# A change to a kernel

A Trainium2 kernel in raw Bass. Each change is traced through the code before it is run; then its result is given, and at the end why.

## The inputs

From the reference program:

~~~python
D_MODEL = 1024
BATCH = 1
SEQ = 256
DEPTH = 2
DEC_BATCH = 1
DEC_SEQ = 256
PAST_LEN = 128
HEAD_DIM = 64
N_Q_HEADS = 8
N_KV_HEADS = 2
Q_PER_KV = N_Q_HEADS // N_KV_HEADS
ATTN_WIDTH = N_Q_HEADS * HEAD_DIM
KV_WIDTH = N_KV_HEADS * HEAD_DIM
WINDOW = 128
ATTN_BLOCK = 128
KEY_SPAN = ATTN_BLOCK + 2 * WINDOW
ROPE_THETA = 10000.0
SSD_HEADS = 16
SSD_HEAD_DIM = 64
SSD_WIDTH = SSD_HEADS * SSD_HEAD_DIM
SSD_GROUPS = 2
SSD_HEADS_PER_GROUP = SSD_HEADS // SSD_GROUPS
SSD_STATE = 128
SSD_CONV = 5
SSD_CHUNK = 128
XBC_WIDTH = SSD_WIDTH + 2 * SSD_GROUPS * SSD_STATE
MIX_WIDTH = ATTN_WIDTH + SSD_WIDTH
IN_PROJ_WIDTH = ATTN_WIDTH + 2 * KV_WIDTH + SSD_WIDTH + XBC_WIDTH + 2 * SSD_HEADS
D_FF = 2816
FFN_CONV = 3
DEEPNORM_ALPHA = (2 * DEPTH) ** 0.25
DEEPNORM_BETA = (8 * DEPTH) ** -0.25
EPS = 1e-5
MASK_VALUE = -1e30
kernel_name = "hymba_style_bidir_ssd_swa_encoder"
_drawn_inputs = setup_inputs
def setup_inputs(seed: int = 0) -> dict:
    key = jax.random.key(seed)
    ks = jax.random.split(key, 24)
    f32 = jnp.float32
    nrm = lambda k, shape: jax.random.normal(k, shape, dtype=f32)
    dt0 = jnp.exp(jax.random.uniform(ks[9], (DEPTH, 2, SSD_HEADS), dtype=f32,
                                     minval=math.log(1e-3), maxval=math.log(1e-1)))
    return {
        "x_prompt": nrm(ks[0], (BATCH, SEQ, D_MODEL)),
        "x_sample": nrm(ks[1], (DEC_BATCH, DEC_SEQ, D_MODEL)),
        "ln_in_g": 1.0 + 0.02 * nrm(ks[2], (D_MODEL,)),
        "ln_in_b": 0.02 * nrm(ks[3], (D_MODEL,)),
        "w_in": nrm(ks[4], (DEPTH, D_MODEL, IN_PROJ_WIDTH)) * D_MODEL ** -0.5,
        "attn_sink": 0.5 * nrm(ks[5], (DEPTH, N_Q_HEADS)),
        "ssd_conv_w": nrm(ks[6], (DEPTH, SSD_CONV, XBC_WIDTH)) * SSD_CONV ** -0.5,
        "ssd_conv_b": 0.02 * nrm(ks[7], (DEPTH, XBC_WIDTH)),
        "ssd_a_log": jnp.log(jax.random.uniform(ks[8], (DEPTH, 2, SSD_HEADS), dtype=f32, minval=1.0, maxval=16.0)),
        "ssd_dt_bias": dt0 + jnp.log(-jnp.expm1(-dt0)),
        "ssd_d": 1.0 + 0.02 * nrm(ks[10], (DEPTH, SSD_HEADS)),
        "ssd_norm_g": 1.0 + 0.02 * nrm(ks[11], (DEPTH, SSD_WIDTH)),
        "w_out": nrm(ks[12], (DEPTH, MIX_WIDTH, D_MODEL)) * (MIX_WIDTH ** -0.5 * DEEPNORM_BETA),
        "ln1_g": 1.0 + 0.02 * nrm(ks[13], (DEPTH, D_MODEL)),
        "ln1_b": 0.02 * nrm(ks[14], (DEPTH, D_MODEL)),
        "w_up": nrm(ks[15], (DEPTH, D_MODEL, 2 * D_FF)) * D_MODEL ** -0.5,
        "ffn_conv_w": nrm(ks[16], (DEPTH, FFN_CONV, D_FF)) * FFN_CONV ** -0.5,
        "ffn_conv_b": 0.02 * nrm(ks[17], (DEPTH, D_FF)),
        "w_down": nrm(ks[18], (DEPTH, D_FF, D_MODEL)) * (D_FF ** -0.5 * DEEPNORM_BETA),
        "ln2_g": 1.0 + 0.02 * nrm(ks[19], (DEPTH, D_MODEL)),
        "ln2_b": 0.02 * nrm(ks[20], (DEPTH, D_MODEL)),
    }
def setup_inputs(seed=0):
    import zlib
    import numpy as np
    out = dict(_drawn_inputs(seed))
    spreads = {}
    factors = {'attn_sink': 8.0,
     'ssd_conv_b': 4.431,
     'ssd_d': 8.0,
     'ssd_norm_g': 6.741,
     'ffn_conv_b': 8.0}
    for name, (base, spread) in spreads.items():
        noise = np.random.default_rng([zlib.crc32(name.encode()), seed]).standard_normal(out[name].shape)
        drawn = base * np.exp(spread * noise) if base else spread * noise
        out[name] = __import__('jax').numpy.asarray(drawn.astype(out[name].dtype))
    for name, factor in factors.items():
        out[name] = (out[name] * factor).astype(out[name].dtype)
    return out
~~~

## The kernel

This version passes the check below. Parts that the changes do not touch are left out, as marked.

~~~python
from contextlib import ExitStack
import functools
import numpy as np
import concourse.bass as bass
from concourse import mybir
F32 = mybir.dt.float32
F32R = mybir.dt.float32r
ALU = mybir.AluOpType
ACT = mybir.ActivationFunctionType
AX_X = mybir.AxisListType.X
P = 128
DEPTH, D_MODEL, SEQ, NSEQ = 2, 1024, 256, 2
TOK = NSEQ * SEQ
BLK = 128
NBLK = TOK // BLK
HEAD = 64
QPK = 4
SSD_HEADS, SSD_WIDTH, STATE = 16, 1024, 128
HPG = 8
D_FF = 2816
CT = D_MODEL // P
FT = D_FF // P
ALPHA = (2 * DEPTH) ** 0.25
EPS = 1e-5
MASK = -1e30
SCALE = HEAD ** -0.5
U_DT = 0
U_K, U_V, U_Q = 1, 2, 3
U_CONV = 7
N_CONV = 12
U_Z = U_CONV + N_CONV
U_OUT = 27
N_OUT = 12
U_UP = U_OUT + N_OUT
U_DOWN = U_UP + 2 * FT
UNITS = U_DOWN + FT
RING = 5
AHEAD = RING - 1
BY_DMA = range(11, 31)
SQ = 32
LAST = 3
FINAL = 4
PM = {}
PF = {}
def _columns(table, widths):
    at = 0
    for name, w in widths:
        table[name] = (at, at + w)
        at += w
    return at
PM_W = _columns(PM, [("conv_w", N_CONV * 5), ("conv_b", N_CONV), ("norm_g", CT), ("sink", 8),
                     ("a_log", 32), ("dt_bias", 32), ("d_col", CT)])
PF_W = _columns(PF, [("conv_w", FT * 3), ("conv_b", FT), ("ln1_g", CT), ("ln1_b", CT),
                     ("ln2_g", CT), ("ln2_b", CT)])
CN = {}
CN_W = _columns(CN, [("ident", P), ("eps", 1), ("ln_g", CT), ("ln_b", CT), ("upper", P), ("lower", P), ("after", P),
                     ("before", P), ("cos", SEQ), ("sin", SEQ),
                     ("delta", HPG), ("neg_low", 1), ("is_a", 1), ("is_b", 1), ("a_of", 2), ("b_of", 2), ("cap_fwd", P), ("cap_bwd", P), ("fold", 32)])
PAIRS = [(g, t) for g in range(2) for t in range(NBLK)]
PRODS = [(i, kind) for i in range(len(PAIRS)) for kind in ("fwd", "bwd", "off")]
CN_HEAD = CN["upper"][0]
ATTN = [(t, m) for t in range(NBLK) for m in range(2)]
A0 = 8
AV_AT = {A0 + 4: 0, A0 + 6: 1, A0 + 8: 2, A0 + 9: 3}
CB_AT = {13: 0, 15: 2}
TOP = float(np.finfo(np.float32).max)
# ... lines 67 to 168 left out
SCHED = mixer_schedule()
FIRST_BANK = 2
PAIR_BANK = (2, 0, 4, 6)
TP_BANKS = ((2, 3, 0, 1), (4, 5, 6, 7))
NORMS = 2 * DEPTH + 1
def unit_bank(n):
    return FIRST_BANK + n if n < 2 else n % 2
def trunk(nc, x_in, units, pm_d, pf_d, cn_d, gb_d, h_d, y_d):
    ctx = ExitStack()
    with ctx:
        def sb(name, shape, dt=F32):
            return ctx.enter_context(nc.sbuf_tensor(name, shape, dt))
        def sem(name):
            return ctx.enter_context(nc.semaphore(name))
        STEP = 2048
        sb("to_step", [P, -(-nc.sbuf_base // STEP) * STEP - nc.sbuf_base], mybir.dt.uint8)
        raw = sb("raw", [P, RING, 1024])
        wlo = nc.alloc_sbuf_tensor_at("wlo", [P, RING, 1024], F32R, offset=nc.sbuf_base - RING * 4096)
        whi = sb("whi", [P, RING, 1024], F32R)
        hhi = sb("hhi", [P, CT, TOK], F32R)
        hlo = sb("hlo", [P, CT, TOK], F32R)
        KB = 1024
        ARENA_KB = 106
# ... lines 192 to 198 left out
        st = sb("st", [P, NBLK, 4])
# ... lines 200 to 207 left out
        def at(name, kb, shape, dtype=F32, start=None):
            return nc.alloc_sbuf_tensor_at(name, shape, dtype, offset=(base if start is None else start) + int(kb * KB))
        hb = at("hb", 0, [P, NBLK, D_MODEL], start=base_h)
# ... lines 211 to 253 left out
        ps = ctx.enter_context(nc.psum_tensor("ps", [P, 8, 512], F32))
        def f(view):
            return view.bitcast(F32)
        def cst(name, lo=0, hi=None):
            a, b = CN[name]
            return cn[:, a + lo:(b if hi is None else a + hi)]
        def pmc(name, lo=0, hi=None):
            a, b = PM[name]
            return pm[:, a + lo:(b if hi is None else a + hi)]
# ... lines 263 to 265 left out
        pm_loaded, pf_loaded = sem("pm_loaded"), sem("pf_loaded")
        raw_loaded = [sem(f"raw_loaded{k}") for k in range(RING)]
        unit_hi, unit_split, unit_used = sem("unit_hi"), sem("unit_split"), sem("unit_used")
        y_stored = sem("y_stored")
        link = sem("dve_link")
# ... lines 271 to 286 left out
        as_const, as_full, as_max = sem("as_const"), sem("as_full"), sem("as_max")
        as_exp, as_den, as_norm = sem("as_exp"), sem("as_den"), sem("as_norm")
        pt_done, ah_done, al_done = sem("pt_done"), sem("ah_done"), sem("al_done")
        rms_sq, rms_pair, rms_mm, rms_std = sem("rms_sq"), sem("rms_pair"), sem("rms_mm"), sem("rms_std")
        rms_high, rms_low = sem("rms_high"), sem("rms_low")
        ssd_normed, sh_done, sl_done = sem("ssd_normed"), sem("sh_done"), sem("sl_done")
        acc_done, ln_sum, ln_mu, ln_var = sem("acc_done"), sem("ln_sum"), sem("ln_mu"), sem("ln_var")
        ln_std, ln_rstd, ln_normed = sem("ln_std"), sem("ln_rstd"), sem("ln_normed")
        ln_table, ln_half = sem("ln_table"), sem("ln_half")
        tp_full, fm_even, fm_odd, ln_hi = sem("tp_full"), sem("fm_even"), sem("fm_odd"), sem("ln_hi")
        h_spilled, h_loaded, gb_loaded, affined = sem("h_spilled"), sem("h_loaded"), sem("gb_loaded"), sem("affined")
        y_scaled, y_ready = sem("y_scaled"), sem("y_ready")
        low_minus = sem("low_minus")
        low_added = [sem(f"low_added{k}") for k in range(RING)]
        h_low, h_lows, entry_low = sem("h_low"), sem("h_lows"), sem("entry_low")
        entry_cols, entry_tp = sem("entry_cols"), sem("entry_tp")
        glu_center, glu_taps, glu_silu = sem("glu_center"), sem("glu_taps"), sem("glu_silu")
        glu_done, glu_hi, glu_ready = sem("glu_done"), sem("glu_hi"), sem("glu_ready")
        aux_use, aux_free, aux_counted = {}, [], {}
        def take(use, free, counted, key, releases, counts=True):
            use[key] = len(free)
            free.append(releases)
            if counts:
                counted[key] = len(counted) + 1
        n_t = 0
        for what, i in SCHED:
            aux = lambda key, rel, c=True: take(aux_use, aux_free, aux_counted, key, rel, c)
            if what == "DTT":
                aux(("DTT", 0), [(dtx_done, 1, 1)])
            elif what == "AA":
                aux(("AA", 0), [(own_split, 1, 1)])
# ... lines 318 to 333 left out
        AUX_N = len(aux_counted)
        def aux_bank(key):
            return 6 + aux_use[key] % 2
        def wait_aux_free(eng, L, key):
            n = aux_use[key] - 2
            if n >= 0:
                for s, per, count in aux_free[n]:
                    eng.wait_ge(s, L * per + count)
        def wait_aux_full(eng, L, key):
            eng.wait_ge(aux_full, L * AUX_N + aux_counted[key])
        def unit(L, n):
            return L * UNITS + n
        def by_dma(m):
            return m < DEPTH * UNITS and m % UNITS in BY_DMA
        def splits(m):
            return sum(not by_dma(n) for n in range(m))
        def adds(m):
            return sum(by_dma(n) for n in range(m))
        def wait_split(eng, m):
            if by_dma(m):
                eng.wait_ge(low_added[m % RING], 16 * sum(by_dma(n) and n % RING == m % RING for n in range(m + 1)))
            else:
                eng.wait_ge(unit_split, splits(m + 1))
        def wait_high(eng, idx, s, j):
            eng.wait_ge(ln_hi, (idx * NSEQ + s) * 4 + j + 1)
        def wait_low(eng, idx, s, j):
            if idx == 0 and s == 0:
                eng.wait_ge(entry_low, j + 1)
            elif idx == 0:
                eng.wait_ge(h_low, j + 1)
            elif j < 2:
                eng.wait_ge(h_low, (idx * NSEQ + s) * 2 + j + 1)
            else:
                eng.wait_ge(h_lows, ((idx - 1) * NSEQ + s) * 2 + j - 1)
        def summed(idx, t):
            return idx * NBLK + max(idx - 1, 0) + t + 1 + (1 if idx and t == NBLK - 1 else 0)
        def transposed(s, c):
            return ps[:, TP_BANKS[s][c // 2], (c % 2) * SEQ:(c % 2 + 1) * SEQ]
        def pair_of(x, s, j):
            return x[:, 2 * j:2 * j + 2, token_cols(s)]
        def dt_raw(m):
            return raw[:, m % RING, 0:CT * 32].rearrange("p (c n) -> p c n", n=32)
        def dt_part(w, m, low):
            return w[:, m % RING, :].rearrange("p (c n) -> p c n", n=P)[:, :, 32 * low:32 * low + 32]
        def token_cols(s):
            return slice(s * SEQ, (s + 1) * SEQ)
        def norm_columns(idx):
            if idx == 0:
                return cst("ln_g"), cst("ln_b")
            which = "ln1" if idx % 2 else "ln2"
            (g0, g1), (b0, b1) = PF[which + "_g"], PF[which + "_b"]
            return pf[:, g0:g1], pf[:, b0:b1]
        block = ctx.enter_context(nc.Block())
        @block.sync
        def _(sp_eng):
            def load(m):
                if m >= RING:
                    sp_eng.wait_ge(unit_used, m - RING + 1)
                if m % UNITS == U_DT:
                    sp_eng.dma_start(raw[:, m % RING, 0:CT * 32], units[m][:, 0:CT * 32]).then_inc(raw_loaded[m % RING], 16)
                else:
                    sp_eng.dma_start(raw[:, m % RING, :], units[m]).then_inc(raw_loaded[m % RING], 16)
            def load_gb(idx):
                sp_eng.dma_start(gb[:], gb_d[idx].unsqueeze(0).broadcast_to((P, 2, D_MODEL))).then_inc(gb_loaded, 16)
            for t in range(2):
                sp_eng.dma_start(hb[:, t, :], x_in[t]).then_inc(x_loaded[t], 16)
            sp_eng.dma_start(cn[:, 0:CN_HEAD], cn_d[:, 0:CN_HEAD]).then_inc(cn_head, 16)
            load(0)
            load(1)
            for t in range(2, NBLK):
                sp_eng.dma_start(hb[:, t, :], x_in[t]).then_inc(x_loaded[t], 16)
            load(2)
            sp_eng.dma_start(cn[:, CN_HEAD:CN_W], cn_d[:, CN_HEAD:CN_W]).then_inc(cn_loaded, 16)
            for m in range(3, RING):
                load(m)
            for L in range(DEPTH):
                for n in range(UNITS):
# ... lines 411 to 419 left out
                    if n == RING + 3:
                        sp_eng.wait_ge(ln_normed, L * 2 * NBLK + NBLK)
                        sp_eng.dma_start(h_d, hb[:]).then_inc(h_spilled, 16)
                    if n == U_CONV + RING:
                        sp_eng.wait_ge(v_done, L + 1)
# ... lines 425 to 435 left out
            for t in range(NBLK):
                for half in range(2):
                    cols = slice(half * 512, (half + 1) * 512)
                    sp_eng.wait_ge(y_ready, 2 * t + half + 1)
                    sp_eng.dma_start(y_d[t][:, cols], hb[:, t, cols]).then_inc(y_stored, 16)
            sp_eng.wait_ge(y_stored, NBLK * 2 * 16)
        @block.gpsimd
        def _(pool):
            def lows(idx):
                for s in range(NSEQ):
                    first = idx == 0 and s == 0
                    for j in () if idx == 0 and s else range(4) if first else (2, 3):
                        pool.wait_ge(ln_hi, (idx * NSEQ + s) * 4 + j + 1)
                        nc.gpsimd.tensor_tensor(pair_of(hlo, s, j), hfm[:, 2 * j:2 * j + 2, :], f(pair_of(hhi, s, j)),
                                                ALU.subtract).then_inc(entry_low if first else h_lows, 1)
            nc.gpsimd.memset(avg[:], 1.0 / D_MODEL).then_inc(avg_set, 1)
            for L in range(DEPTH):
                if L:
                    wait_low(pool, 2 * L, 1, 1)
                    wait_low(pool, 2 * L, 1, 3)
                else:
                    pool.wait_ge(x_loaded[1], 16)
                pool.dma_start(pm[:], pm_d[L]).then_inc(pm_loaded, 16)
                pool.dma_start(pf[:], pf_d[L]).then_inc(pf_loaded, 16)
                if L == 0:
                    lows(0)
                    pool.wait_ge(ln_normed, NBLK)
                nc.gpsimd.memset(ln_dt[:, :, :, 1, :], 0.0).then_inc(ln_zeroed, 1)
                nc.gpsimd.memset(la_sides[:, 512:528], 0.0).then_inc(ln_zeroed, 1)
                nc.gpsimd.memset(f(off_w[:]), 0.0).then_inc(off_zeroed, 1)
                pool.wait_ge(pm_loaded, L * 16 + 16)
                for what, i in SCHED:
                    if what in ("S", "SH") and by_dma(unit(L, i - 1)):
                        m = unit(L, i - 1)
                        pool.wait_ge(low_minus, adds(m + 1))
                        pool.dma_start(wlo[:, m % RING, :], units[m], accum_op=ALU.add).then_inc(low_added[m % RING], 16)
                    elif what == "AN":
                        pool.wait_ge(as_den, L * 8 + i + 1)
                        for kt in range(2):
                            keys = sc[i % 2][:, :, kt * P:(kt + 1) * P]
                            nc.gpsimd.tensor_tensor(keys, keys, ast[:, i % 2, 5, :].unsqueeze(2).broadcast_to((P, QPK, P)),
                                                    ALU.mult).then_inc(as_norm, 1)
                    elif what == "XS":
                        if i == 8:
                            pool.wait_ge(cb_done, L * 8 + 8)
                        pool.wait_ge(silu_done, L * N_CONV + i + 1)
                        c = i - 4
                        nc.gpsimd.tensor_tensor(x_d[c // 4][:, c % 4, :], xsc[:, i % 2, :],
                                                pmc("d_col", c, c + 1).broadcast_to((P, TOK)), ALU.mult).then_inc(xd_done, 1)
                    elif what == "MV":
                        if i == 0:
                            pool.wait_ge(cum_done, L + 1)
                            pool.wait_ge(as_full, L * 8 + 8)
                        elif i == 2:
                            pool.wait_ge(pt_done, L * 8 + 7)
                        elif i == 3:
                            pool.wait_ge(pt_done, L * 8 + 8)
                        nc.gpsimd.tensor_tensor(heads[i][:],
                                                cum_a[:, i * P:(i + 1) * P].unsqueeze(1).broadcast_to((P, HPG, P)),
                                                cst("delta").unsqueeze(2).broadcast_to((P, HPG, P)),
                                                ALU.mult).then_inc(heads_done, 1)
                lows(2 * L + 1)
                if L < DEPTH - 1:
                    lows(2 * L + 2)
        @block.scalar
        def _(act):
            A = nc.scalar.activation
            def split(m):
                if m < DEPTH * UNITS:
                    act.wait_ge(raw_loaded[m % RING], (m // RING) * 16 + 16)
                    if m % UNITS == U_DT:
                        A(dt_part(whi, m, 0), dt_raw(m), ACT.Copy).then_inc(unit_hi, 1)
                    else:
                        A(whi[:, m % RING, :], raw[:, m % RING, :], ACT.Copy).then_inc(unit_hi, 1)
                    if by_dma(m):
                        act.wait_ge(unit_hi, m + 1)
                        A(wlo[:, m % RING, :], f(whi[:, m % RING, :]), ACT.Copy, scale=-1.0).then_inc(low_minus, 1)
            def squares(idx, t):
                act.wait_ge(ln_mu, (idx - 1) * NBLK + t + 1)
                A(junk[:], hb[:, t, :], ACT.Square, bias=st[:, t, 1:2], accum_out=st[:, t, 2:3]).then_inc(ln_var, 1)
                act.wait_ge(ln_var, (idx - 1) * NBLK + t + 1)
                A(st[:, t, 3:4], st[:, t, 2:3], ACT.Sqrt, scale=1.0 / D_MODEL, bias=cst("eps")).then_inc(ln_std, 1)
            def root_first(t):
                act.wait_ge(ln_sum, t + 1)
                A(st[:, t, 3:4], st[:, t, 2:3], ACT.Sqrt, bias=cst("eps")).then_inc(ln_std, 1)
            def wide(idx, s, j):
                gam, bet = norm_columns(idx)
# ... lines 523 to 530 left out
                for c in (2 * j, 2 * j + 1):
                    A(hfm[:, c, :], transposed(s, c), ACT.Identity, scale=gam[:, c:c + 1],
                      bias=bet[:, c:c + 1]).then_inc(fm_odd, 1)
            def high(idx, s, j):
                if j % 2:
                    act.wait_ge(fm_odd, (idx * NSEQ + s) * 4 + j + 1)
                else:
                    act.wait_ge(fm_even, (idx * NSEQ + s) * 4 + j + 2)
                A(pair_of(hhi, s, j), hfm[:, 2 * j:2 * j + 2, :], ACT.Copy).then_inc(ln_hi, 1)
            def highs(idx, s):
                wide(idx, s, 1)
                high(idx, s, 0)
                high(idx, s, 1)
                high(idx, s, 2)
                wide(idx, s, 3)
                high(idx, s, 3)
            def layer_norm(idx, first):
# ... lines 548 to 551 left out
                high(idx, 0, 1)
                squares(idx, 2)
                high(idx, 0, 2)
                wide(idx, 0, 3)
                high(idx, 0, 3)
                squares(idx, 3)
                split(first + 2)
                highs(idx, 1)
                split(first + 3)
            def root_table():
                A(spare[:], cst("eps"), ACT.Sqrt).then_inc(ln_table, 1)
            act.wait_ge(cn_head, 16)
            root_table()
            root_first(0)
            root_first(1)
            split(0)
            split(1)
            highs(0, 0)
            root_first(2)
            split(2)
            root_first(3)
            highs(0, 1)
            split(3)
            act.wait_ge(cn_loaded, 16)
            act.wait_ge(avg_set, 1)
            A(avg_r[:], avg[:], ACT.Copy).then_inc(as_const, 1)
            for L in range(DEPTH):
                act.wait_ge(pm_loaded, L * 16 + 16)
                for what, i in SCHED:
                    if what in ("S", "SH"):
                        split(unit(L, i))
                    elif what == "E" and i == U_DT:
                        act.wait_ge(unit_used, L * UNITS + i + 1)
                        A(zt[0:64, :], ps[0:64, unit_bank(i), :], ACT.Copy).then_inc(dt_copied, 1)
                    elif what == "E" and U_CONV <= i < U_Z:
                        j = i - U_CONV
# ... lines 588 to 590 left out
                        elif j == 0:
                            act.wait_ge(h_spilled, L * 16 + 16)
                        A(cv[:, j % 2, :], ps[:, i % 2, :], ACT.Identity, scale=pmc("conv_w", 5 * j + 2, 5 * j + 3),
                          bias=pmc("conv_b", j, j + 1)).then_inc(conv_center, 1)
                    elif what == "E" and i < U_Z:
                        m = i - U_K
                        act.wait_ge(unit_used, L * UNITS + i + 1)
                        if i != U_V:
# ... lines 599 to 601 left out
                            for q in range(4):
                                A(ropet[n % 2][32 * q:32 * q + 32, :], ps[32 * (q ^ 1):32 * (q ^ 1) + 32, unit_bank(i), :],
                                  ACT.Copy).then_inc(rope_swapped, 1)
                        else:
                            wait_aux_full(act, L, ("DTT", 0))
                        dst = zt[:] if i == U_V else qk[:, 4 if i == U_K else i - U_Q, :]
                        A(dst, ps[:, unit_bank(i), :], ACT.Copy).then_inc(proj_copied, 1)
                    elif what == "E":
                        c = i - U_Z
                        act.wait_ge(unit_used, L * UNITS + i + 1)
                        if c >= 1:
                            act.wait_ge(zs_done, L * CT + c)
                        A(zt[:], ps[:, i % 2, :], ACT.Tanh, scale=0.5).then_inc(tanh_done, 1)
                    elif what == "SILU":
                        act.wait_ge(conv_taps, L * 4 * N_CONV + 4 * i + 4)
# ... lines 617 to 621 left out
                        dst = bc[:, i, :] if i < 4 else xsc[:, i % 2, :]
                        A(dst, cv[:, i % 2, :], ACT.Tanh, scale=0.5).then_inc(conv_tanh, 1)
                    elif what == "SP":
                        act.wait_ge(dt_abs, L + 1)
                        A(sp[:, 2, :], sp[:, 1, :], ACT.Exp, scale=-1.0).then_inc(dt_exp, 1)
                        A(neg_a[:], pmc("a_log"), ACT.Exp).then_inc(dt_exp, 1)
                    elif what == "SP2":
                        act.wait_ge(dt_floor, L + 1)
                        A(sp[:, 2, :], sp[:, 4, :], ACT.Ln).then_inc(dt_log, 1)
                    elif what == "SM":
                        wait_aux_full(act, L, ("AA", 0))
                        A(own_hi[:], ps[:, aux_bank(("AA", 0)), :], ACT.Copy).then_inc(own_high, 1)
                        wait_aux_full(act, L, ("AO", 0))
                        for d in range(2):
                            rows = slice(d * 64, d * 64 + 64)
                            src = ps[rows, aux_bank(("AO", 0)), :].rearrange("p (a b s) -> p a b s", b=2, s=P)[:, :, d, :]
                            A(off_hi[rows, :, :], src, ACT.Copy).then_inc(off_high, 1)
                    elif what == "T":
                        wait_aux_full(act, L, ("T", i))
                        A(xs_tm[:, :, (i - 4) * P:(i - 3) * P], ps[:, aux_bank(("T", i)), :].rearrange("p (t c) -> p t c", c=P),
                          ACT.Copy, scale=0.5).then_inc(t_evac, 1)
                    elif what == "CB":
                        wait_aux_full(act, L, (what, i))
                        src = ps[:, aux_bank((what, i)), :].rearrange("p (g b q) -> p g b q", g=2, q=P)
                        for own in (True, False):
                            t = i if own else i ^ 1
                            A(cb[:, 0 if own else 1, 2 * t:2 * t + 2, :], src[:, :, t % 2, :], ACT.Copy,
                              scale=0.25).then_inc(cb_done, 1)
                    elif what == "VT":
                        wait_aux_full(act, L, ("VT", 0))
                        A(v_tm[:], ps[:, aux_bank(("VT", 0)), :].rearrange("p (t c) -> p t c", c=P),
                          ACT.Copy).then_inc(v_done, 1)
                    elif what == "SE":
                        i, kind = PRODS[i]
# ... lines 656 to 675 left out
                    elif what == "AV":
                        wait_aux_full(act, L, ("AV", i))
                        A(ahi[:, 0:QPK, i * BLK:(i + 1) * BLK].rearrange("p j (a q) -> p a j q", q=SQ),
                          ps[:, 4:8, 0:QPK * SQ].rearrange("p a (j q) -> p a j q", q=SQ), ACT.Copy).then_inc(ah_done, 1)
                    elif what == "SQ":
                        act.wait_ge(gated, L * 8 + (4 if i < 4 else 8))
# ... lines 682 to 684 left out
                    elif what == "RS":
                        act.wait_ge(rms_pair, L * 7 + 7)
                        A(rms_hi[:], rms_sum[0][:], ACT.Copy).then_inc(rms_high, 1)
                    elif what == "RMS":
                        act.wait_ge(rms_mm, L + 1)
                        A(std[:], ps[:, aux_bank(("RS", 0)), :], ACT.Sqrt, bias=cst("eps")).then_inc(rms_std, 1)
                    elif what == "RN":
                        act.wait_ge(ssd_normed, L * CT + i + 1)
                        A(ahi[:, QPK + i, :], zs[:, i, :], ACT.Copy).then_inc(sh_done, 1)
                act.wait_ge(pf_loaded, L * 16 + 16)
                layer_norm(2 * L + 1, unit(L, U_UP))
                def glu(k):
# ... lines 697 to 700 left out
                    A(gcv[:], ps[:, bank, :], ACT.Identity, scale=pf[:, k * 3 + w0 + 1:k * 3 + w0 + 2],
                      bias=pf[:, k + v0:k + v0 + 1]).then_inc(glu_center, 1)
                    split(unit(L, n + AHEAD))
                    act.wait_ge(glu_taps, (L * FT + k + 1) * 2)
                    if L * FT + k:
                        act.wait_ge(glu_done, L * FT + k)
                    A(gsg[:], gcv[:], ACT.Silu).then_inc(glu_silu, 1)
                    split(unit(L, n + 1 + AHEAD))
                    act.wait_ge(glu_done, L * FT + k + 1)
                    A(uhi[:, k, :], guf[:], ACT.Copy).then_inc(glu_hi, 1)
                for k in range(FT):
                    glu(k)
                act.wait_ge(ln_table, L + 1)
                root_table()
                for n in range(U_DOWN, UNITS - LAST + 1):
                    split(unit(L, n + AHEAD))
                if L < DEPTH - 1:
                    layer_norm(2 * L + 2, unit(L, UNITS))
# ... lines 719 to 722 left out
        def _(pe):
            mm = nc.tensor.matmul
            def three(out, slot, cols, xhi, xlo, start, stop):
                mm(out, whi[:, slot, cols], xhi, start=start, stop=False)
                mm(out, whi[:, slot, cols], xlo, start=False, stop=False)
                return mm(out, wlo[:, slot, cols], xhi, start=False, stop=stop)
            def by_columns(slot, bank, between=None):
                for c in range(CT):
                    if between and c == CT // 2:
                        between()
                    last = three(ps[:, bank, :], slot, slice(c * P, (c + 1) * P), hhi[:, c, :], hlo[:, c, :],
                                 c == 0, c == CT - 1)
                last.then_inc(unit_used, 1)
# ... lines 736 to 752 left out
            def mixed(L, i):
                pe.wait_ge(silu_done, L * N_CONV + 4)
                wait_aux_free(pe, L, ("CB", i))
                for g in range(2):
                    last = mm(ps[:, aux_bank(("CB", i)), g * SEQ:(g + 1) * SEQ], bc[:, g, i * BLK:(i + 1) * BLK],
                              bc[:, 2 + g, i // 2 * SEQ:(i // 2 + 1) * SEQ], start=True, stop=True)
                last.then_inc(aux_full, 1)
            def keep_warm(n, bank):
                for _ in range(n):
                    mm(ps[:, bank, 0:P], avg[:], avg[:], start=True, stop=True)
            def part(idx, used, n, s, kind, tiles):
                slot, bank = (used + n) % RING, (FIRST_BANK, FIRST_BANK + 1, 0)[n]
                for c in tiles:
                    x = (hlo if kind == "hi lo" else hhi)[:, c, token_cols(s)]
                    w = (wlo if kind == "lo hi" else whi)[:, slot, c * P:(c + 1) * P]
                    out = ps[:, bank, token_cols(s)]
                    if n == 0 and idx % 2 == 0:
                        out, w = ps[0:64, bank, token_cols(s)], whi[:, slot, c * P:c * P + 64]
                    stop = c == CT - 1 and kind == ("hi lo" if n == 0 and idx % 2 == 0 else "lo hi")
                    last = mm(out, w, x, start=c == 0 and kind == "hi hi", stop=stop, skip_group_check=True)
                    if s and stop:
                        last.then_inc(unit_used, 1)
            def entry_units():
                pe.wait_ge(unit_split, 1)
                for j in range(2):
                    wait_high(pe, 0, 0, j)
                    part(0, 0, 0, 0, "hi hi", (2 * j, 2 * j + 1))
                pe.wait_ge(unit_hi, 2)
                part(0, 0, 1, 0, "hi hi", range(4))
                for j in range(2):
                    wait_low(pe, 0, 0, j)
                    for n in range(2):
                        part(0, 0, n, 0, "hi lo", (2 * j, 2 * j + 1))
                    wait_high(pe, 0, 0, j + 2)
                    for n in range(2):
                        part(0, 0, n, 0, "hi hi", (2 * j + 4, 2 * j + 5))
                wait_low(pe, 0, 0, 2)
                for n in range(2):
                    part(0, 0, n, 0, "hi lo", (4, 5))
                transposes(0, 2)
                pe.wait_ge(unit_hi, 3)
                part(0, 0, 2, 0, "hi hi", range(CT))
                transposes(0, 3)
# ... lines 796 to 859 left out
            def transposes(idx, t):
                s = t // 2
                pe.wait_ge(ln_normed, idx * NBLK + t + 1)
                pe.wait_ge(ln_sum, summed(idx, 2 * s + 1))
                for c in range(CT):
                    last = nc.tensor.transpose(transposed(s, c)[:, (t % 2) * BLK:(t % 2 + 1) * BLK],
                                               hb[:, t, c * P:(c + 1) * P], ident)
                last.then_inc(tp_full, 1)
            def three_rows(bank, slot, xhi, xlo, start, stop):
                t, half = divmod(bank, 2)
                rows, cols = slice(t * BLK, (t + 1) * BLK), slice(half * 512, (half + 1) * 512)
                mm(ps[:, bank, :], xhi[:, rows], whi[:, slot, cols], start=start, stop=False)
                mm(ps[:, bank, :], xlo[:, rows], whi[:, slot, cols], start=False, stop=False)
                return mm(ps[:, bank, :], xhi[:, rows], wlo[:, slot, cols], start=False, stop=stop)
            def by_rows(slot, xhi, xlo, start=False, before=None, banks=range(8), ends=True):
                for b in banks:
                    if before and b in before:
                        pe.wait_ge(*before[b])
                    last = three_rows(b, slot, xhi, xlo, start, False)
                if ends:
                    last.then_inc(unit_used, 1)
# ... lines 881 to 897 left out
                    last.then_inc(acc_done, 1)
            def final_units(units4, used):
                for t in range(NBLK):
                    for half in range(2):
                        for j, (slot, xhi, xlo) in enumerate(units4):
                            if t == 0 and half == 0:
                                wait_split(pe, used + j)
                            last = three_rows(2 * t + half, slot, xhi, xlo, False, j == FINAL - 1)
                        if half or t == NBLK - 1:
                            last.then_inc(acc_done, 1)
            pe.wait_ge(avg_set, 1)
            keep_warm(18, 7)
            pe.wait_ge(cn_head, 16)
            for half in range(2):
                for t in range(2):
                    pe.wait_ge(ln_normed, 2 if t and half else 1)
                    if t and not half:
                        pe.wait_ge(entry_cols, 1)
                    for c in range(4 * half, 4 * half + 4):
                        last = nc.tensor.transpose(transposed(0, c)[:, t * BLK:(t + 1) * BLK], hb[:, t, c * P:(c + 1) * P], ident)
                    if half:
                        last.then_inc(tp_full, 1)
                    elif t:
                        last.then_inc(entry_tp, 1)
            keep_warm(8, 7)
            for L in range(DEPTH):
                for what, i in SCHED:
                    if what == "G" and i == 0:
                        if L == 0:
                            entry_units()
                        else:
                            first_units(L * 2, unit(L, 0))
                    elif what == "G" and i < 3:
# ... lines 931 to 1052 left out
                    elif what == "SD":
# ... lines 1054 to 1059 left out
                        for c in range(4):
                            for own in (True, False):
                                for half in range(2):
# ... lines 1063 to 1065 left out
                                    last = mm(ps[half * HEAD:(half + 1) * HEAD, bank, c * P:(c + 1) * P],
                                              xs_tm[:, t if own else t ^ 1, at0:at0 + HEAD], w[:, n, :],
                                              start=own, stop=not own, skip_group_check=True)
                        last.then_inc(aux_full, 1)
                    elif what == "AS":
# ... lines 1071 to 1107 left out
                            before[b] = (glu_done, L * FT + p + 1)
                    by_rows(unit(L, U_DOWN + k) % RING, uhi[:, k, :], ulo[:, k, :], k == 0, before, banks)
                if L < DEPTH - 1:
                    wait_split(pe, unit(L, UNITS) - 1)
                pe.wait_ge(glu_ready, L * FT + FT)
                downs = [(unit(L, U_DOWN + k) % RING, uhi[:, k, :], ulo[:, k, :]) for k in range(FT - count, FT)]
                if L < DEPTH - 1:
                    last_units(2 * L + 2, downs)
                else:
                    final_units(downs, unit(L, UNITS - FINAL))
        @block.vector
        def _(dve):
            V = nc.vector
            def split(m):
                if m < DEPTH * UNITS and not by_dma(m):
                    dve.wait_ge(unit_hi, m + 1)
                    if m % UNITS == U_DT:
                        V.tensor_tensor(dt_part(whi, m, 1), dt_raw(m), f(dt_part(whi, m, 0)),
                                        ALU.subtract).then_inc(unit_split, 1)
                        return
                    V.tensor_tensor(wlo[:, m % RING, :], raw[:, m % RING, :], f(whi[:, m % RING, :]),
                                    ALU.subtract).then_inc(unit_split, 1)
            def gain(idx, h, i):
                t, row = i % NBLK, i // NBLK
                if i == 0:
                    dve.wait_ge(gb_loaded, idx * 16 + 16)
                if row:
                    dve.wait_ge(affined, idx * 2 * NBLK + t + 1)
                V.tensor_tensor(h[:, t, :], h[:, t, :], gb[:, row, :], ALU.add if row else ALU.mult).then_inc(affined, 1)
            def sums(idx, t):
                dve.wait_ge(acc_done, (idx - 1) * NBLK + t + 1)
                dve.wait_ge(affined, (idx - 1) * 2 * NBLK + NBLK + t + 1)
                h = ha if idx % 2 else hb
                V.scalar_tensor_tensor(out=hb[:, t, :].rearrange("p (b n) -> p b n", b=2),
                                       in0=h[:, t, :].rearrange("p (b n) -> p b n", b=2), scalar=ALPHA,
                                       in1=ps[:, 2 * t:2 * t + 2, :], op0=ALU.mult, op1=ALU.add,
                                       accum_out=st[:, t, 0:1]).then_inc(ln_sum, 1)
                dve.wait_ge(ln_sum, summed(idx, t))
                V.tensor_scalar(st[:, t, 1:2], st[:, t, 0:1], -1.0 / D_MODEL, None, ALU.mult).then_inc(ln_mu, 1)
            def last_sums(idx, last_unit):
                t = NBLK - 1
                h = ha if idx % 2 else hb
                dve.wait_ge(affined, idx * 2 * NBLK)
                for half in range(2):
# ... lines 1152 to 1154 left out
                    else:
                        dve.wait_ge(unit_used, last_unit)
                    V.scalar_tensor_tensor(out=hb[:, t, cols], in0=h[:, t, cols], scalar=ALPHA,
                                           in1=ps[:, 2 * t + half, :], op0=ALU.mult, op1=ALU.add,
                                           accum_out=st[:, t, 2 * half:2 * half + 1]).then_inc(ln_sum, 1)
                dve.wait_ge(ln_sum, summed(idx, t))
                V.tensor_scalar(st[:, t, 1:2], st[:, t, 0:1], st[:, t, 2:3], -1.0 / D_MODEL, ALU.add,
                                ALU.mult).then_inc(ln_mu, 1)
            def moments(t):
                for half in range(2):
                    dve.wait_ge(x_loaded[t], 16)
                    V.bn_stats(moms[:, t, half, :], hb[:, t, half * 512:(half + 1) * 512]).then_inc(ln_half, 1)
                dve.wait_ge(ln_half, 2 * t + 2)
                V.bn_aggr(st[:, t, 1:3], moms[:, t, :, :]).then_inc(ln_sum, 1)
            def normed_first(t):
                rstd(0, t)
                dve.wait_ge(ln_rstd, t + 1)
                if t == 1:
                    for half in range(2):
                        x = hb[:, t, half * 512:(half + 1) * 512]
                        V.tensor_scalar(x, x, st[:, t, 1:2], st[:, t, 3:4], ALU.subtract, ALU.mult).then_inc(
                            ln_normed if half else entry_cols, 1)
                else:
                    V.tensor_scalar(hb[:, t, :], hb[:, t, :], st[:, t, 1:2], st[:, t, 3:4], ALU.subtract,
                                    ALU.mult).then_inc(ln_normed, 1)
            def rstd(idx, t):
                dve.wait_ge(ln_std, idx * NBLK + t + 1)
                V.reciprocal(st[:, t, 3:4], st[:, t, 3:4]).then_inc(ln_rstd, 1)
            def normed(idx, t):
                rstd(idx, t)
                dve.wait_ge(ln_rstd, idx * NBLK + t + 1)
                V.tensor_scalar(hb[:, t, :], hb[:, t, :], st[:, t, 1:2], st[:, t, 3:4], ALU.add, ALU.mult).then_inc(ln_normed, 1)
            def affine(idx, s, j):
                gam, bet = norm_columns(idx)
                if idx == 0 and s == 0 and j < 2:
                    dve.wait_ge(entry_tp, 1)
                else:
                    dve.wait_ge(tp_full, idx * NBLK + 2 * s + 2)
                if idx:
                    dve.wait_ge(affined, idx * 2 * NBLK)
                if s:
                    wait_low(dve, idx, 0, j)
                for c in (2 * j, 2 * j + 1):
                    V.tensor_scalar(hfm[:, c, :], transposed(s, c), gam[:, c:c + 1], bet[:, c:c + 1],
                                    ALU.mult, ALU.add).then_inc(fm_even, 1)
            def low(idx, s, j):
                dve.wait_ge(ln_hi, (idx * NSEQ + s) * 4 + j + 1)
                V.tensor_tensor(pair_of(hlo, s, j), hfm[:, 2 * j:2 * j + 2, :], f(pair_of(hhi, s, j)),
                                ALU.subtract).then_inc(h_low, 1)
            def layer_norm(idx, first):
                for t in range(2):
                    sums(idx, t)
                    if t == 0:
                        split(first + 1)
                    normed(idx, t)
                sums(idx, 2)
                affine(idx, 0, 0)
                affine(idx, 0, 2)
                low(idx, 0, 0)
                low(idx, 0, 1)
                last_sums(idx, first)
                normed(idx, 2)
                normed(idx, 3)
                split(first + 2)
                affine(idx, 1, 0)
                affine(idx, 1, 2)
                low(idx, 1, 0)
                low(idx, 1, 1)
                split(first + 3)
            moments(0)
            moments(1)
            normed_first(0)
            normed_first(1)
            dve.wait_ge(cn_head, 16)
            affine(0, 0, 0)
            split(0)
            affine(0, 0, 2)
            moments(2)
            moments(3)
            normed_first(2)
            normed_first(3)
            split(1)
            affine(0, 1, 0)
            affine(0, 1, 2)
            low(0, 1, 0)
            low(0, 1, 1)
            split(2)
            low(0, 1, 2)
            low(0, 1, 3)
            split(3)
            count = [0]
            def chain(ins):
                count[0] += 1
                ins.then_inc(link, 1)
                dve.wait_ge(link, count[0])
            for L in range(DEPTH):
                dve.wait_ge(pm_loaded, L * 16 + 16)
                for what, i in SCHED:
                    if what in ("S", "SL"):
                        split(unit(L, i))
                    elif what in ("F", "F1", "F2", "F3") and U_CONV <= i < U_Z:
                        j = i - U_CONV
# ... lines 1257 to 1282 left out
                    elif what == "SX":
                        X, AB = sp[:, 0, :], sp[:, 1, :]
                        wait_aux_full(dve, L, ("DTT", 0))
                        bias = pmc("dt_bias").unsqueeze(1).broadcast_to((P, NBLK, 32))
                        V.tensor_tensor(X.rearrange("p (t c) -> p t c", c=32),
                                        ps[:, aux_bank(("DTT", 0)), 0:128].rearrange("p (t c) -> p t c", c=32),
                                        bias, ALU.add).then_inc(dtx_done, 1)
                        dve.wait_ge(dtx_done, L + 1)
                        V.scalar_tensor_tensor(out=AB, in0=X, scalar=-1.0, in1=X, op0=ALU.mult, op1=ALU.max).then_inc(dt_abs, 1)
# ... lines 1292 to 1314 left out
                    elif what == "SP2":
                        X, E_ = sp[:, 0, :], sp[:, 2, :]
# ... lines 1317 to 1400 left out
                        chain(V.scalar_tensor_tensor(out=other, in0=cst("after" if t % 2 else "before").unsqueeze(1).broadcast_to((P, QPK, P)),
                                                     scalar=MASK / SCALE, in1=other, op0=ALU.mult, op1=ALU.add))
# ... lines 1403 to 1491 left out
                for t in range(NBLK):
# ... lines 1493 to 1499 left out
                    rstd(idx, t)
                    dve.wait_ge(ln_rstd, idx * NBLK + t + 1)
                    dve.wait_ge(y_scaled, t + 1)
                    for half in range(2):
# ... lines 1504 to 1526 left out
    def by_columns(w):
        n = w.shape[1] // P
        return w.reshape(CT, P, n, P).transpose(2, 1, 0, 3).reshape(n, P, D_MODEL)
    def channels(v):
        return v.reshape(-1, P).T
    def by_halves(v):
        return v.reshape(-1, 2, 2, 2, 4).transpose(0, 1, 3, 2, 4).reshape(-1, 32)
    def everywhere(v):
        return np.broadcast_to(v.reshape(1, -1), (P, v.size))
# ... lines 1536 to 1574 left out
def kernel(**inputs):
# ... lines 1576 to 1579 left out
    for name, a in lay_out(**{k: np.asarray(v) for k, v in inputs.items()}).items():
        a = np.ascontiguousarray(a)
        arrays[f"in_{name}"] = a
        args.append(nc.dram_tensor(f"in_{name}", a.shape, mybir.dt.from_np(a.dtype), kind="ExternalInput").ap())
    h_d = nc.dram_tensor("h_kept", (P, NBLK, D_MODEL), F32, kind="Internal").ap()
    y_d = nc.dram_tensor("out_y", (NBLK, P, D_MODEL), F32, kind="ExternalOutput").ap()
# ... lines 1586 to 1590 left out
~~~

## The check

Each version is built for the chip and then run in the instruction-level simulator with its race detector on. The run must end, and the outputs must be finite and agree with the reference within bounds. A version can fail by a data race, a semaphore race, a deadlock, NaN or inf, wrong values, a read of memory that it has not written, or a refusal by the build. The simulator fills memory that was never written with NaN and refuses most reads of bytes that still belong to an earlier tile.

## Change 1, to the kernel above

~~~diff
--- before.py
+++ after.py
@@ -299,6 +299,7 @@
         low_minus = sem("low_minus")
         low_added = [sem(f"low_added{k}") for k in range(RING)]
         h_low, h_lows, entry_low = sem("h_low"), sem("h_lows"), sem("entry_low")
+        entry_shift, entry_act = sem("entry_shift"), sem("entry_act")
         entry_cols, entry_tp = sem("entry_cols"), sem("entry_tp")
         glu_center, glu_taps, glu_silu = sem("glu_center"), sem("glu_taps"), sem("glu_silu")
         glu_done, glu_hi, glu_ready = sem("glu_done"), sem("glu_hi"), sem("glu_ready")
@@ -449,6 +450,10 @@
                         nc.gpsimd.tensor_tensor(pair_of(hlo, s, j), hfm[:, 2 * j:2 * j + 2, :], f(pair_of(hhi, s, j)),
                                                 ALU.subtract).then_inc(entry_low if first else h_lows, 1)
             nc.gpsimd.memset(avg[:], 1.0 / D_MODEL).then_inc(avg_set, 1)
+            def entry_high():
+                pool.wait_ge(raw_loaded[1], 16)
+                pool.wait_ge(unit_hi, 1)
+                nc.gpsimd.tensor_copy(whi[:, 1, :], raw[:, 1, :]).then_inc(unit_hi, 1)
             for L in range(DEPTH):
                 if L:
                     wait_low(pool, 2 * L, 1, 1)
@@ -458,6 +463,7 @@
                 pool.dma_start(pm[:], pm_d[L]).then_inc(pm_loaded, 16)
                 pool.dma_start(pf[:], pf_d[L]).then_inc(pf_loaded, 16)
                 if L == 0:
+                    entry_high()
                     lows(0)
                     pool.wait_ge(ln_normed, NBLK)
                 nc.gpsimd.memset(ln_dt[:, :, :, 1, :], 0.0).then_inc(ln_zeroed, 1)
@@ -564,8 +570,11 @@
             root_table()
             root_first(0)
             root_first(1)
+            act.wait_ge(entry_shift, 1)
+            for half in range(2):
+                x = hb[:, 0, half * 512:(half + 1) * 512]
+                A(x, x, ACT.Identity, scale=st[:, 0, 3:4], bias=st[:, 0, 0:1]).then_inc(ln_normed if half else entry_act, 1)
             split(0)
-            split(1)
             highs(0, 0)
             root_first(2)
             split(2)
@@ -910,9 +919,10 @@
             pe.wait_ge(cn_head, 16)
             for half in range(2):
                 for t in range(2):
-                    pe.wait_ge(ln_normed, 2 if t and half else 1)
-                    if t and not half:
-                        pe.wait_ge(entry_cols, 1)
+                    if half:
+                        pe.wait_ge(ln_normed, 2)
+                    else:
+                        pe.wait_ge(entry_cols if t else entry_act, 1)
                     for c in range(4 * half, 4 * half + 4):
                         last = nc.tensor.transpose(transposed(0, c)[:, t * BLK:(t + 1) * BLK], hb[:, t, c * P:(c + 1) * P], ident)
                     if half:
@@ -1223,7 +1233,9 @@
                 split(first + 3)
             moments(0)
             moments(1)
-            normed_first(0)
+            rstd(0, 0)
+            dve.wait_ge(ln_rstd, 1)
+            V.tensor_scalar(st[:, 0, 0:1], st[:, 0, 1:2], st[:, 0, 3:4], -1.0, ALU.mult, ALU.mult).then_inc(entry_shift, 1)
             normed_first(1)
             dve.wait_ge(cn_head, 16)
             affine(0, 0, 0)
~~~

### Trace

1. The hunks in order:
   - New semaphores `entry_shift` and `entry_act`.
   - Pool gains `entry_high`, which waits on `raw_loaded[1]` and `unit_hi`, copies `raw[:, 1, :]` to `whi[:, 1, :]`, and increments `unit_hi`.
   - Pool calls it at L == 0, before `lows(0)`.
   - ACT waits `entry_shift`, normalises `hb[:, 0, :]` in two halves (increments `entry_act`, then `ln_normed`), and loses `split(1)`.
   - PE's first transposes wait `entry_act` / `entry_cols` in half 0 and `ln_normed` 2 in half 1.
   - DVE replaces `normed_first(0)` by `rstd(0, 0)` and a write of `st[:, 0, 0:1]`.

2. DVE shift. `rstd(0, 0)` waits `ln_std` 1, set by ACT's `root_first(0)`, then overwrites `st[:, 0, 3:4]` with the reciprocal and raises `ln_rstd` to 1. The wait on `ln_rstd` 1 stands before the new op reads that column. The mean in `st[:, 0, 1:2]` comes from `bn_aggr`, whose `ln_sum` ACT awaited before raising `ln_std`. The result is mean * rstd * -1, one column with a pointer scalar and an immediate. ACT then forms x*rstd - mean*rstd, which equals the former (x - mean)*rstd. Values and write order are sound, and `entry_shift` is attached to the writer.

3. Is `hb[:, 0, :]` safe for ACT? The DVE `bn_stats` reads waited on `x_loaded[0]`, and `bn_aggr` waited on `ln_half` 2, so `entry_shift` 1 follows both the load and the reads. Each ACT half reads and writes the same 512 columns in place, and the halves are disjoint. Operands are SBUF fp32 with [P, 1] scale and bias, which ACTIVATE takes. `st[:, 0, 0:1]` is next written by `sums` in the first layer, far behind the transposes. That closes.

4. PE's waits. Half 0, t = 0 needs columns 0..511 of tile 0, and `entry_act` 1 gives that. Half 0, t = 1 needs `entry_cols` 1, set by `normed_first(1)` half 0. Half 1 needs the second halves of both tiles, and `ln_normed` 2 stands for the ACT and DVE increments together.

5. Can `ln_normed` 2 be met without ACT's increment? DVE's own second increment would be `normed_first(2)`. Before it stands `affine(0, 0, 2)`, which waits `tp_full` 2. PE raises `tp_full` only after passing `ln_normed` 2. So at that wait only two increments exist and both are required. Later waits of 3 and 4 in `transposes` and on Pool follow increments that come after `tp_full` 2. The two engines share the semaphore here without ambiguity of count.

6. Does the new ACT wait close a cycle? ACT: `root_first(0)` and `root_first(1)` need `ln_sum` 1 and 2, both raised before DVE's `rstd(0, 0)`. DVE needs `ln_std` 1, then raises `entry_shift`; ACT proceeds, then `split(0)` raises `unit_hi` to 1. Pool waits on that 1 and on `raw_loaded[1]`, filled by SP's `load(1)`, which for m = 1 has no `unit_used` wait. DVE's `affine(0, 0, 0)` waits `entry_tp`, which needs `entry_act` and `entry_cols`. No engine waits backwards.

7. The Pool copy. It reads fp32 SBUF and writes F32R SBUF; Pool's `lows` already writes F32R `hlo`, so no PSUM or DMA-cast rule is touched. The 1024 elements match `raw[:, 1, :]`. Unit 1 is not `U_DT`, so the full width is right. DVE `split(1)` subtracts `f(whi[:, 1, :])` afterwards, so high plus low still makes the weight.

8. Now count `unit_hi`. Before the change ACT alone raised it: `split(0)` to 1, `split(1)` to 2, `split(2)` to 3, on one strict FIFO queue. After it, ACT's `split(0)` gives one, Pool's `entry_high` one, and ACT's `split(2)` one. Pool's increment is ordered after the first by `pool.wait_ge(unit_hi, 1)`. Is ACT's `split(2)` ordered after Pool's?

9. ACT between `split(0)` and `split(2)`: `highs(0, 0)` and `root_first(2)`. `high` waits `fm_even` or `fm_odd`, from DVE's `affine(0, 0, ...)` and ACT's own `wide`. For s = 0 `affine` has no `wait_low`; it waits `entry_tp` or `tp_full` 2, both raised by PE before `entry_units`. `root_first(2)` waits `ln_sum` 3, from DVE `moments(2)`; ahead of it DVE ran `split(0)`, which asks only `unit_hi` 1. `split(2)` itself waits `raw_loaded[2]` 16, a different semaphore from unit 1's. None of these printed waits depends on Pool's copy. Part of `wide` is left out (lines 523 to 530), so a wait there cannot be read.

10. The waiters. PE in `entry_units` has `pe.wait_ge(unit_hi, 2)` and then reads `whi` slot 1 in `part(0, 0, 1, 0, "hi hi", range(4))`. DVE `split(1)` waits `unit_hi` 2 and reads the same slot. If Pool is late, for example because unit 1's DMA lands after unit 2's (the Trainium skill says completion is not FIFO per issuing engine), ACT's `split(2)` takes the count from 1 to 2. Either wait then opens with `whi[:, 1, :]` unwritten by Pool. The value 2 can be met by different increments on different engines.

11. Does a later count suffer too? PE's `unit_hi` 3 needs all three, unless `split(3)` comes first. That lies behind `highs(0, 1)`, whose `fm_even` needs DVE `affine(0, 1, 0)` with `wait_low(dve, 0, 0, 0)`, hence Pool's `lows(0)` issued after the copy. The ambiguity is therefore local to the threshold 2.

12. Weighing. The layer-norm half of the change holds in values, order and progress. The weight half leaves Pool's and ACT's increments of `unit_hi` unordered while PE and DVE wait for 2. Likely timing has Pool's copy done before ACT reaches `split(2)`, so values may well come out right and the data accesses would look ordered in the run. The race detector is then expected to object to the semaphore itself, ahead of any data race on `whi` slot 1. The forecast is a semaphore race on `unit_hi`.

Verdict before the run: it fails with a semaphore race (chance of passing: 12 in 100).

### Result

The version failed with a semaphore race.

~~~text
SemaphoreRace: Activation (I-871) increments semaphore 114:unit_hi from 2 to 3 and is not ordered after PE (I-2584)'s wait for it >= 2, which can be met by Pool (I-617) (incremented it to 2) and also by this update: on hardware the wait may pass after either.
~~~

## Trying a fix

Step 10 found it: Activation (I-871) is the `split(2)` increment, here from 2 to 3; Pool (I-617) is `entry_high`; PE (I-2584) is `pe.wait_ge(unit_hi, 2)` in `entry_units`. ACT must wait for 2 before `split(2)`, which also covers the wait in DVE's `split(1)`.

~~~diff
--- before.py
+++ after.py
@@ -578,4 +578,5 @@
             highs(0, 0)
             root_first(2)
+            act.wait_ge(unit_hi, 2)
             split(2)
             root_first(3)
~~~

At the new wait ACT has raised `unit_hi` once, so only Pool can supply 2. The increment of `split(2)` then follows both increments counted by the waits of PE and DVE, and later ones follow in ACT's order. No cycle appears: Pool needs only `x_loaded[1]`, `raw_loaded[1]` and ACT's `split(0)`. Remaining risks are a fault hidden behind the first, in the shared `ln_normed` or in Pool's F32R rounding; both look small. Chance of passing: 88 in 100.

The patched version passed the check.

The run confirms that `act.wait_ge(unit_hi, 2)` removes the reported race and closes no cycle, and it shows no second fault; the patched version was not run on a chip. The patch cures the fault: 2 can now come only from Pool. It gives up an overlap, since ACT's `split(2)` and all ACT work behind it now wait for Pool's copy. The rest of the change stands.

## Why change 1 failed

An increment that a wait for at least a count did not count is safe when it is ordered after that wait, or after the increments that the wait counted; ordered after neither, it races if it can meet the wait in place of one of them. The message states the first half, and the second half is settled from the tools' source. Before the change ACT alone raised `unit_hi`, in queue order, so each count stood for one fixed `split`.

A chip could be harmed too: the Trainium skill's architecture overview says engines run in parallel and are ordered only by semaphores, so an early pass would feed the matmuls whatever slot 1 held before the copy.

The trace in hindsight. The forecast was right, and for the right cause. Steps 8, 9 and 10 decided it and hold. Step 9 rested partly on the left-out lines of `wide`, and the failing run settles that no wait there orders the pair. Step 12's remark that Pool would likely be early is a guess about timing, though the message does show Pool making 2. Step 5's clearance of `ln_normed`, raised by both ACT and DVE, was left open by the failing run, which stopped at `unit_hi`. The patched version leaves those lines as they were and passed, so the clearance stands.

To carry over. When one unit's work moves to another engine but keeps incrementing the old shared counter, check for each intermediate threshold whether the old engine's next increment is ordered after the waits it could meet, or after the increments that those waits count.
